# Start-up phase: layer-0 shift and scale products, their column reduction, the first modulation, and the order of the opening steps

A Trainium2 kernel in Tile, reviewed for correctness before it was run.

## The reference

~~~python
import math
import jax, jax.numpy as jnp
from jax import lax
import numpy as np
D_MODEL = 1024
BATCH = 1
SEQ = 256
DEPTH = 2
CTX_LEN = 256
GRID_W = 64
N_MIXERS = 2
N_HEADS = 8
HEAD_DIM = 64
V_DIM = 2 * HEAD_DIM
QK_WIDTH = N_HEADS * 2 * HEAD_DIM
V_WIDTH = N_HEADS * V_DIM
ROPE_THETA = 10000.0
ROPE_PAIRS = HEAD_DIM // 4
N_FOURIER_GROUPS = 4
FOURIER_GROUP = D_MODEL // N_FOURIER_GROUPS
D_FF = 2816
N_MOD = 9
Q_BLOCK = 128
EPS = 1e-6
N_ATTN_LAYERS = (DEPTH + N_MIXERS - 1) // N_MIXERS
N_FOURIER_LAYERS = DEPTH // N_MIXERS
kernel_name = "hybrid_diffattn_fnet_macaron_dit_block"
def rms_norm(x, g):
    x32 = x.astype(jnp.float32)
    y = x32 * lax.rsqrt(jnp.mean(x32 * x32, axis=-1, keepdims=True) + EPS)
    return (y * g.astype(jnp.float32)).astype(x.dtype)
def modulate(h, shift, scale):
    return h * (1 + scale) + shift
def swiglu(h, w_gu, w_d):
    g, u = jnp.split(h @ w_gu, 2, axis=-1)
    return (jax.nn.silu(g) * u) @ w_d
def ada_params(cond, w_mod, b_mod):
    m = jax.nn.silu(cond) @ w_mod + b_mod
    m = m.reshape(m.shape[:-1] + (N_MOD, 1, D_MODEL))
    return [m[..., k, :, :] for k in range(N_MOD)]
def axial_rope_tables(n_tokens):
    rows = n_tokens // GRID_W
    row = jnp.repeat(jnp.arange(rows, dtype=jnp.float32), GRID_W)
    col = jnp.tile(jnp.arange(GRID_W, dtype=jnp.float32), rows)
    inv_freq = ROPE_THETA ** (-(jnp.arange(ROPE_PAIRS, dtype=jnp.float32) / ROPE_PAIRS))
    ang = jnp.concatenate([row[:, None] * inv_freq, col[:, None] * inv_freq], axis=-1)
    ang = ang.reshape(n_tokens, 2, ROPE_PAIRS)
    return jnp.cos(ang), jnp.sin(ang)
def apply_axial_rope(t, cos, sin):
    shp = t.shape
    t = t.reshape(shp[:-1] + (2, 2, ROPE_PAIRS))
    t1, t2 = t[..., 0, :], t[..., 1, :]
    cs = cos.astype(t.dtype)[:, None, None]
    sn = sin.astype(t.dtype)[:, None, None]
    out = jnp.stack([t1 * cs - t2 * sn, t2 * cs + t1 * sn], axis=-2)
    return out.reshape(shp)
def diff_attn_core(q, k, v, lam):
    s = jnp.einsum('bqhcd,bkhcd->bhcqk', q.astype(jnp.float32), k.astype(jnp.float32))
    p = jax.nn.softmax(s * (1.0 / math.sqrt(HEAD_DIM)), axis=-1)
    a = p[:, :, 0] - lam * p[:, :, 1]
    return jnp.einsum('bhqk,bkhe->bqhe', a.astype(v.dtype), v)
def split_qkv(h, w_qkv):
    b, n, _ = h.shape
    qkv = h @ w_qkv
    q = qkv[..., :QK_WIDTH].reshape(b, n, N_HEADS, 2, HEAD_DIM)
    k = qkv[..., QK_WIDTH:2 * QK_WIDTH].reshape(b, n, N_HEADS, 2, HEAD_DIM)
    v = qkv[..., 2 * QK_WIDTH:].reshape(b, n, N_HEADS, V_DIM)
    return q, k, v
def diff_head_out(o, sub_g, w_o, lambda_init):
    b, n = o.shape[:2]
    o = rms_norm(o, sub_g) * (1.0 - lambda_init)
    return o.reshape(b, n, V_WIDTH) @ w_o
def diff_attention(hx, hy, w_qkv, w_o, q_g, k_g, lq1, lk1, lq2, lk2, sub_g,
                   lambda_init, cos, sin, with_ctx_queries):
    b, n, _ = hx.shape
    lam = (jnp.exp(jnp.sum(lq1.astype(jnp.float32) * lk1.astype(jnp.float32)))
           - jnp.exp(jnp.sum(lq2.astype(jnp.float32) * lk2.astype(jnp.float32)))
           + lambda_init)
    q, k, v = split_qkv(hx, w_qkv)
    q = apply_axial_rope(rms_norm(q, q_g), cos, sin)
    k = apply_axial_rope(rms_norm(k, k_g), cos, sin)
    qy, ky, vy = split_qkv(hy, w_qkv)
    ky = rms_norm(ky, k_g)
    keys = jnp.concatenate([ky, k], axis=1)
    vals = jnp.concatenate([vy, v], axis=1)
    nb = n // Q_BLOCK
    qb = q.reshape(b, nb, Q_BLOCK, N_HEADS, 2, HEAD_DIM).swapaxes(0, 1)
    ob = lax.map(lambda qq: diff_attn_core(qq, keys, vals, lam), qb)
    o = ob.swapaxes(0, 1).reshape(b, n, N_HEADS, V_DIM)
    out_x = diff_head_out(o, sub_g, w_o, lambda_init)
    out_y = None
    if with_ctx_queries:
        qy = rms_norm(qy, q_g)
        oy = diff_attn_core(qy, ky, vy, lam)
        out_y = diff_head_out(oy, sub_g, w_o, lambda_init)
    return out_x, out_y
def fourier_mix(h, w_f):
    b, n, d = h.shape
    hg = h.astype(jnp.float32).reshape(b, n, N_FOURIER_GROUPS, FOURIER_GROUP)
    f = jnp.fft.fft2(hg, axes=(1, 3), norm="ortho").real
    return f.reshape(b, n, d).astype(h.dtype) @ w_f
def setup_inputs(seed: int = 0) -> dict:
    key = jax.random.key(seed)
    ks = jax.random.split(key, 24)
    nrm = jax.random.normal
    f32 = jnp.float32
    NA, NF = N_ATTN_LAYERS, N_FOURIER_LAYERS
    return {
        "x": nrm(ks[0], (BATCH, SEQ, D_MODEL), f32),
        "c": nrm(ks[1], (BATCH, D_MODEL), f32),
        "ctx": nrm(ks[2], (BATCH, CTX_LEN, D_MODEL), f32),
        "c_ctx": nrm(ks[3], (D_MODEL,), f32),
        "norm_g": 1.0 + 0.05 * nrm(ks[4], (DEPTH, 3, D_MODEL), f32),
        "w_mod": 0.5 * nrm(ks[5], (DEPTH, D_MODEL, N_MOD * D_MODEL), f32) * D_MODEL ** -0.5,
        "b_mod": 0.01 * nrm(ks[6], (DEPTH, N_MOD * D_MODEL), f32),
        "ffn1_w_gu": nrm(ks[7], (DEPTH, D_MODEL, 2 * D_FF), f32) * D_MODEL ** -0.5,
        "ffn1_w_d": nrm(ks[8], (DEPTH, D_FF, D_MODEL), f32) * D_FF ** -0.5,
        "ffn2_w_gu": nrm(ks[9], (DEPTH, D_MODEL, 2 * D_FF), f32) * D_MODEL ** -0.5,
        "ffn2_w_d": nrm(ks[10], (DEPTH, D_FF, D_MODEL), f32) * D_FF ** -0.5,
        "attn_w_qkv": nrm(ks[11], (NA, D_MODEL, 2 * QK_WIDTH + V_WIDTH), f32) * D_MODEL ** -0.5,
        "attn_w_o": nrm(ks[12], (NA, V_WIDTH, D_MODEL), f32) * V_WIDTH ** -0.5,
        "attn_q_g": 1.0 + 0.05 * nrm(ks[13], (NA, HEAD_DIM), f32),
        "attn_k_g": 1.0 + 0.05 * nrm(ks[14], (NA, HEAD_DIM), f32),
        "attn_lam_q1": 0.1 * nrm(ks[15], (NA, HEAD_DIM), f32),
        "attn_lam_k1": 0.1 * nrm(ks[16], (NA, HEAD_DIM), f32),
        "attn_lam_q2": 0.1 * nrm(ks[17], (NA, HEAD_DIM), f32),
        "attn_lam_k2": 0.1 * nrm(ks[18], (NA, HEAD_DIM), f32),
        "attn_sub_g": 1.0 + 0.05 * nrm(ks[19], (NA, V_DIM), f32),
        "fourier_w": nrm(ks[20], (NF, D_MODEL, D_MODEL), f32) * D_MODEL ** -0.5,
    }
def reference(x, c, ctx, c_ctx, norm_g, w_mod, b_mod, ffn1_w_gu, ffn1_w_d, ffn2_w_gu,
              ffn2_w_d, attn_w_qkv, attn_w_o, attn_q_g, attn_k_g, attn_lam_q1, attn_lam_k1,
              attn_lam_q2, attn_lam_k2, attn_sub_g, fourier_w):
    n_lat = x.shape[1]
    cos, sin = axial_rope_tables(n_lat)
    y = ctx
    for i in range(DEPTH):
        kind = i % N_MIXERS
        ctx_needed_after = any(j % N_MIXERS == 0 for j in range(i + 1, DEPTH))
        ctx_in_layer = ctx_needed_after or kind == 0
        mx = ada_params(c, w_mod[i], b_mod[i])
        x = x + 0.5 * mx[2] * swiglu(modulate(rms_norm(x, norm_g[i, 0]), mx[0], mx[1]),
                                     ffn1_w_gu[i], ffn1_w_d[i])
        if ctx_in_layer:
            my = ada_params(c_ctx, w_mod[i], b_mod[i])
            y = y + 0.5 * my[2] * swiglu(modulate(rms_norm(y, norm_g[i, 0]), my[0], my[1]),
                                         ffn1_w_gu[i], ffn1_w_d[i])
        hx = modulate(rms_norm(x, norm_g[i, 1]), mx[3], mx[4])
        if kind == 0:
            a = i // N_MIXERS
            hy = modulate(rms_norm(y, norm_g[i, 1]), my[3], my[4])
            lambda_init = 0.8 - 0.6 * math.exp(-0.3 * i)
            ox, oy = diff_attention(hx, hy, attn_w_qkv[a], attn_w_o[a], attn_q_g[a],
                                    attn_k_g[a], attn_lam_q1[a], attn_lam_k1[a],
                                    attn_lam_q2[a], attn_lam_k2[a], attn_sub_g[a],
                                    lambda_init, cos, sin, ctx_needed_after)
            x = x + mx[5] * ox
            if ctx_needed_after:
                y = y + my[5] * oy
        else:
            f = i // N_MIXERS
            x = x + mx[5] * fourier_mix(hx, fourier_w[f])
            if ctx_needed_after:
                hy = modulate(rms_norm(y, norm_g[i, 1]), my[3], my[4])
                y = y + my[5] * fourier_mix(hy, fourier_w[f])
        x = x + 0.5 * mx[8] * swiglu(modulate(rms_norm(x, norm_g[i, 2]), mx[6], mx[7]),
                                     ffn2_w_gu[i], ffn2_w_d[i])
        if ctx_needed_after:
            y = y + 0.5 * my[8] * swiglu(modulate(rms_norm(y, norm_g[i, 2]), my[6], my[7]),
                                         ffn2_w_gu[i], ffn2_w_d[i])
    return x
_drawn_inputs = setup_inputs
def setup_inputs(seed=0):
    import zlib
    import numpy as np
    out = dict(_drawn_inputs(seed))
    spreads = {}
    factors = {'norm_g': 2.694,
     'b_mod': 3.318,
     'attn_q_g': 8.0,
     'attn_k_g': 8.0,
     'attn_lam_q1': 6.559,
     'attn_lam_k1': 8.0,
     'attn_lam_q2': 6.974,
     'attn_lam_k2': 8.0,
     'attn_sub_g': 4.837}
    for name, (base, spread) in spreads.items():
        noise = np.random.default_rng([zlib.crc32(name.encode()), seed]).standard_normal(out[name].shape)
        drawn = base * np.exp(spread * noise) if base else spread * noise
        out[name] = __import__('jax').numpy.asarray(drawn.astype(out[name].dtype))
    for name, factor in factors.items():
        out[name] = (out[name] * factor).astype(out[name].dtype)
    return out
~~~

## The kernel before

This version passed the check below.

~~~python
from contextlib import ExitStack, contextmanager, nullcontext
import concourse.bass as bass
import concourse.tile as tile
from concourse import mybir
from concourse.masks import make_identity
from concourse._compat import with_exitstack
F32 = mybir.dt.float32
F32R = mybir.dt.float32r
AF = mybir.ActivationFunctionType
ALU = mybir.AluOpType
AX = mybir.AxisListType
P = 128
D = 1024
KT = D // P
NT = 256
DFF = 2816
JT = DFF // P
JH = JT // 2
NH = 8
HD = 64
EPS = 1e-6
LAMBDA_INIT = 0.8 - 0.6 * 1.0
SLICES = ((0, 6), (6, 12), (12, 17), (17, 22))
START = "0 1 x0 x1 2 x2 3 x3 n 4 5 f0 f1 6 f2 7 g0 f3 g1 f4 c f5 f6 f7"
WARM = 12
XR_G = (1, 3, 5, 7)
ADA_SPLIT = 3
ROOM_GU0 = 5.1
ROOM_D0 = 2.2
ROOM1 = 0.75
ADA_FROM = 4
ADA0_FROM = 3
BASE = (0, 1, 2, 3, 5, 6, 8, 11, 12, 13, 15)
LAST = (0, 1, 2, 3, 4, 5, 6, 7, 8, 10, 12)
OFF = (1, 11, 20, 29)
FILL = "k0 q0 q1 k1 v0 q2 k2 v1 q3 k3 v2 v3 - - w"
PRE = 6
AHEAD = 60
URGENT = 200
PIECES = 4
NRAW = 3
NHI = 2
MORE0 = dict(raw=5)
MORE1 = dict(raw=1, whi=1, wlo=1)
MORE2 = dict(raw=1, whi=1, wlo=1)
C_COND = 0
C_NG = C_COND + 2 * KT
C_BM = C_NG + 6 * KT
C_SG = C_BM + 2 * 72
C_END = C_SG + 1
R_QG, R_KG, R_LQ1, R_LK1, R_LQ2, R_LK2 = range(0, 6 * HD, HD)
T_COS = 0
T_SIN = T_COS + 2 * HD
T_FD = T_SIN + 2 * HD
NFD = 258
T_TD = T_FD + 2 * NFD
T_END = T_TD + 2 * 3 * NT
@with_exitstack
def tile_kernel(ctx: ExitStack, tc, xyT, small, rows, tables, w_mod0, w_mod, w_gu, w_d0, w_d, w_qkv, w_o, w_f, out):
    nc = tc.nc
    V, S, G, PE = nc.vector, nc.scalar, nc.gpsimd, nc.tensor
    const = ctx.enter_context(tc.tile_pool(name="const", bufs=1))
    raws = ctx.enter_context(tc.tile_pool(name="raws", bufs=NRAW))
    whi = ctx.enter_context(tc.tile_pool(name="whi", bufs=NHI))
    wlo = ctx.enter_context(tc.tile_pool(name="wlo", bufs=NHI))
    work = ctx.enter_context(tc.tile_pool(name="work", bufs=2))
    tiny = ctx.enter_context(tc.tile_pool(name="tiny", bufs=4))
    psA = ctx.enter_context(tc.tile_pool(name="psA", bufs=2, space=bass.MemoryType.PSUM))
    psB = ctx.enter_context(tc.tile_pool(name="psB", bufs=2, space=bass.MemoryType.PSUM))
    psC = ctx.enter_context(tc.tile_pool(name="psC", bufs=2, space=bass.MemoryType.PSUM))
    def pB(name):
        return psB.tile([P, 512], F32, tag="psB", name=name)
    def pC(name):
        return psC.tile([P, 512], F32, tag="psC", name=name)
    def pA(name):
        return psA.tile([P, 2, 512], F32, tag="psA", name=name)
    def split(hi, lo, src):
        S.copy(hi, src)
        V.tensor_sub(lo, src, hi.bitcast(F32))
    class Ring:
        def __init__(self, pool, tag, dtype):
            self.base, self.tag, self.dtype = [pool] * pool_bufs[tag], tag, dtype
            self.extra, self.i = [], 0
        def tile(self, name):
            slots = self.base + self.extra
            pool = slots[self.i % len(slots)]
            self.i += 1
            return pool.tile([P, 2048], self.dtype, tag=self.tag, name=f"{self.tag}_{name}")
    pool_bufs = {"raw": NRAW, "whi": NHI, "wlo": NHI}
    rings = {"raw": Ring(raws, "raw", F32), "whi": Ring(whi, "whi", F32R), "wlo": Ring(wlo, "wlo", F32R)}
    @contextmanager
    def more_buffers(name, **counts):
        with ExitStack() as st:
            for tag, n in counts.items():
                pool = st.enter_context(tc.tile_pool(name=f"{name}_{tag}", bufs=n))
                rings[tag].extra = [pool] * n
                rings[tag].i = 0
            yield
            for tag in counts:
                rings[tag].extra = []
    def unit(ap, cols, name):
        with tc.high_priority(offset=AHEAD):
            raw = rings["raw"].tile(name)
            nc.sync.dma_start(raw[:, :cols], ap)
            hi, lo = rings["whi"].tile(name), rings["wlo"].tile(name)
            for i in range(PIECES):
                c = slice(i * cols // PIECES, (i + 1) * cols // PIECES)
                split(hi[:, c], lo[:, c], raw[:, c])
        return hi, lo
    def mm3(ps, sh, sl, mh, ml, start, stop):
        PE.matmul(ps, sh, mh, start=start, stop=False)
        PE.matmul(ps, sh, ml, start=False, stop=False)
        PE.matmul(ps, sl, mh, start=False, stop=stop)
    mhalf = const.tile([P, 8], F32, name="mhalf")
    V.memset(mhalf, -0.5)
    def rsqrt(y, v):
        G.tensor_tensor(y, v, mhalf[:, :v.shape[-1]], op=ALU.pow)
    sm = const.tile([P, C_END], F32, name="sm")
    nc.sync.dma_start(sm, small)
    xy = const.tile([P, KT, 2 * NT], F32, name="xy")
    ident = const.tile([P, P], F32, name="ident")
    make_identity(nc, ident)
    rw = const.tile([P, 2 * HD], F32, name="rw")
    G.dma_start(rw, rows[:, :2 * HD].partition_broadcast(P))
    ones = const.tile([P, P], F32, name="ones")
    V.memset(ones, 1.0)
    cs = const.tile([P, KT, 2], F32, name="cs")
    S.activation(cs, sm[:, C_COND:C_NG].rearrange("p (s k) -> p k s", s=2), AF.Silu)
    mod = const.tile([P, 2, 2, 9, KT], F32, name="mod")
    amul = const.tile([P, 2, 2, 3, KT], F32, name="amul")
    def first_products(dt, spool):
        raw = rings["raw"].tile(f"m0{dt}")
        nc.sync.dma_start(raw, w_mod0[dt])
        ps = pC(f"psr{dt}")
        for k in range(KT):
            PE.matmul(ps[:2, :256], cs[:, k, :], raw[:, k * 256:(k + 1) * 256], start=k == 0, stop=k == KT - 1)
        row = spool.tile([P, 256], F32, tag="row", name=f"mrow{dt}", bufs=4)
        S.copy(row[:2, :256], ps[:2, :256])
        return row
    bm1 = const.tile([P, KT], F32, name="bm1")
    V.tensor_scalar_add(bm1, sm[:, C_BM + KT:C_BM + 2 * KT], 1.0)
    def first_columns(dt, row):
        pt = pB(f"pst{dt}")
        for m in (1, 0):
            PE.matmul(pt[:, 2 * m:2 * m + 2], row[:2, m * P:(m + 1) * P], ident[:2, :2], start=True, stop=True)
        V.tensor_scalar(amul[:, 0, :, 0, dt], pt[:, 2:4], bm1[:, dt:dt + 1], sm[:, C_NG + dt:C_NG + dt + 1],
                        op0=ALU.add, op1=ALU.mult)
        V.tensor_scalar_add(mod[:, 0, :, 0, dt], pt[:, 0:2], sm[:, C_BM + dt:C_BM + dt + 1])
    def products(w, c, out_col, pool):
        junk = pool.tile([P, D], F32, tag="junk", name="junk")
        V.scalar_tensor_tensor(junk, w, 1.0, c, op0=ALU.mult, op1=ALU.mult, accum_out=out_col)
    cond_x = const.tile([P, D], F32, name="cond_x")
    def condition(sb, s):
        nc.sync.dma_start(sb, rows[:, 6 * HD + s * D:6 * HD + (s + 1) * D].partition_broadcast(P))
        S.activation(sb, sb, AF.Silu)
    def ada_steps(pool, todo, conds):
        for layer, m, streams in todo:
            col = tiny.tile([P, 2, KT], F32, tag="mcols", name=f"mcols_{layer}_{m}", bufs=2)
            for q in range(4):
                raw = rings["raw"].tile(f"m{layer}{m}{q}")
                nc.sync.dma_start(raw, w_mod[layer * 9 + m - 2, q])
                for i in range(2):
                    dt = 2 * q + i
                    for s in range(streams):
                        products(raw[:, i * D:(i + 1) * D], conds[s], col[:, s, dt:dt + 1], pool)
                if q == 3:
                    w = m // 3
                    b0 = C_BM + layer * 72 + m * KT
                    for s in range(streams):
                        V.tensor_add(mod[:, layer, s, m], col[:, s], sm[:, b0:b0 + KT])
                        if m % 3 == 1:
                            g0 = C_NG + (layer * 3 + w) * KT
                            V.scalar_tensor_tensor(amul[:, layer, s, w], mod[:, layer, s, m], 1.0, sm[:, g0:g0 + KT],
                                                   op0=ALU.add, op1=ALU.mult)
                        elif m % 3 == 2 and w != 1:
                            V.tensor_scalar_mul(mod[:, layer, s, m], mod[:, layer, s, m], 0.5)
                yield 2.3 * streams
    tails = {}
    def sumsq(acc, dt, sl, eng=G):
        if dt == 0:
            S.activation(acc[:, sl], xy[:, dt, sl], AF.Square)
            return
        sq = work.tile([P, 512], F32, tag="sq", name="sq")
        S.activation(sq[:, sl], xy[:, dt, sl], AF.Square)
        if dt == KT - 1:
            tails[sl.start] = sq
        else:
            eng.tensor_add(acc[:, sl], acc[:, sl], sq[:, sl])
    def rstd_cols(acc, sl, name):
        nt = (sl.stop - sl.start) // P
        ps = pB(f"ss_{name}")
        sq = tails.pop(sl.start)
        for t in range(nt):
            c = slice(sl.start + t * P, sl.start + (t + 1) * P)
            PE.matmul(ps[:, t:t + 1], acc[:, c], ones[:, 0:1], start=True, stop=False)
            PE.matmul(ps[:, t:t + 1], sq[:, c], ones[:, 0:1], start=False, stop=True)
        v = tiny.tile([P, nt], F32, tag="nv", name=f"nv_{name}", bufs=2)
        rc = tiny.tile([P, nt], F32, tag="rc", name=f"rc_{name}", bufs=2)
        V.tensor_scalar(v, ps[:, :nt], 1.0 / D, EPS, op0=ALU.mult, op1=ALU.add)
        rsqrt(rc, v)
        return rc
    def finish_rstd(acc, sl, name, r=None):
        n = sl.stop - sl.start
        with tc.high_priority(offset=URGENT):
            rc = rstd_cols(acc, sl, name)
            ps = pB(f"rb_{name}")
            for t in range(n // P):
                PE.matmul(ps[:, t * P:(t + 1) * P], rc[:, t:t + 1].to_broadcast([P, P]), ident, start=True, stop=True)
            if r is None:
                r = work.tile([P, NT], F32, tag="rstd", name=f"rstd_{name}", bufs=2)
            S.copy(r, ps[:, :n])
        return r
    def new_acc(name):
        return work.tile([P, 512], F32, tag="ssacc", name=f"ssacc_{name}", bufs=1)
    SX, SY = slice(0, NT), slice(NT, 2 * NT)
    xop_hi = const.tile([P, KT, 2 * NT], F32R, name="xop_hi")
    xop_lo = const.tile([P, KT, 2 * NT], F32R, name="xop_lo")
    def modulated(layer, w, s, r, dt):
        sl = (SX, SY)[s]
        h = work.tile([P, 512], F32, tag="hh", name="hmod")
        sh = mod[:, layer, s, 3 * w, dt:dt + 1]
        V.scalar_tensor_tensor(h[:, :NT], xy[:, dt, sl], amul[:, layer, s, w, dt:dt + 1], r, op0=ALU.mult, op1=ALU.mult)
        S.activation(xop_hi[:, dt, sl], h[:, :NT], AF.Identity, bias=sh)
        V.scalar_tensor_tensor(xop_lo[:, dt, sl], h[:, :NT], sh, xop_hi[:, dt, sl].bitcast(F32),
                               op0=ALU.add, op1=ALU.subtract)
    def scaled_shift(layer, w):
        sh = mod[:, layer, 0, 3 * w].unsqueeze(2).to_broadcast([P, KT, 2])
        split(xop_hi[:, :, NT:NT + 2], xop_lo[:, :, NT:NT + 2], sh)
    def scaled(layer, w, dt):
        a = amul[:, layer, 0, w, dt:dt + 1]
        S.activation(xop_hi[:, dt, :NT], xy[:, dt, :NT], AF.Copy, scale=a)
        V.scalar_tensor_tensor(xop_lo[:, dt, :NT], xy[:, dt, :NT], a, xop_hi[:, dt, :NT].bitcast(F32),
                               op0=ALU.mult, op1=ALU.subtract)
    def gate_up(layer, f, j, n, rstd, h_hi, h_lo, jj, fpool):
        nn = n if rstd is None else NT + 2
        hi, lo = (layer == f == 0 and early.pop(j, None)) or unit(w_gu[layer, f, j], 2048, f"gu{layer}{f}{j}")
        ps = pA(f"gu_{layer}_{f}_{j}")
        for part in range(2):
            for k in range(KT):
                c = k * 256 + part * P
                mm3(ps[:, part, :nn], hi[:, c:c + P], lo[:, c:c + P], xop_hi[:, k, :nn], xop_lo[:, k, :nn],
                    k == 0, k == KT - 1)
        sg = work.tile([P, 512], F32, tag="sg", name="sg")
        h = work.tile([P, 512], F32, tag="hh", name="hh")
        if rstd is None:
            S.activation(sg[:, :n], ps[:, 0, :n], AF.Silu)
            V.tensor_mul(h[:, :n], sg[:, :n], ps[:, 1, :n])
        else:
            shw = tiny.tile([P, 2], F32, tag="shw", name="shw")
            S.copy(shw, ps[:, :, NT])
            gu = fpool.tile([P, 2, NT], F32, tag="gus", name="gus", bufs=2)
            V.tensor_mul(gu, ps[:, :, :NT], rstd.unsqueeze(1).to_broadcast([P, 2, NT]))
            S.activation(sg[:, :n], gu[:, 0, :], AF.Silu, bias=shw[:, 0:1])
            V.scalar_tensor_tensor(h[:, :n], gu[:, 1, :], shw[:, 1:2], sg[:, :n], op0=ALU.add, op1=ALU.mult)
        split(h_hi[:, jj, :], h_lo[:, jj, :], h[:, :n])
    def down(layer, f, dt, sl, hi, lo, c0, h_hi, h_lo, cnt, even=None, urgent=False):
        n = sl.stop - sl.start
        ps = (even or pB, pC)[dt % 2](f"dn_{layer}_{f}_{dt}_{sl.start}")
        if even and dt % 2 == 0:
            ps = ps[:, 0]
        for jj in range(cnt):
            c = c0 + jj * P
            mm3(ps[:, :n], hi[:, c:c + P], lo[:, c:c + P], h_hi[:, jj, sl], h_lo[:, jj, sl], jj == 0, jj == cnt - 1)
        with tc.high_priority(offset=URGENT) if urgent else nullcontext():
            for s in range(2):
                so = (SX, SY)[s]
                if sl.start <= so.start and so.stop <= sl.stop:
                    V.scalar_tensor_tensor(xy[:, dt, so], ps[:, so.start - sl.start:so.stop - sl.start],
                                           mod[:, layer, s, 6 * f + 2, dt:dt + 1], xy[:, dt, so],
                                           op0=ALU.mult, op1=ALU.add)
    def ffn(layer, f, rstd, fpool, after, step):
        for half in range(2):
            h_hi = fpool.tile([P, JH, NT], F32R, tag="h_hi", name=f"h_hi_{layer}_{f}_{half}")
            h_lo = fpool.tile([P, JH, NT], F32R, tag="h_lo", name=f"h_lo_{layer}_{f}_{half}")
            for jj in range(JH):
                gate_up(layer, f, half * JH + jj, NT, rstd, h_hi, h_lo, jj, fpool)
                if f == 0 or half * JH + jj >= ADA_FROM:
                    step(ROOM1)
            for dt in range(KT):
                hi, lo = unit(w_d[layer * 2 + f - 1, half, dt], JH * P, f"d{layer}{f}{half}{dt}")
                down(layer, f, dt, SX, hi, lo, 0, h_hi, h_lo, JH, None, half == 1)
                if half == 1:
                    after(dt)
                step(ROOM1)
    class Steps:
        def __init__(self, gen):
            self.gen, self.due = gen, 0.0
        def __call__(self, room):
            self.due += room
            while self.due > 0:
                cost = next(self.gen, None)
                if cost is None:
                    return
                self.due -= cost
        def rest(self):
            for _ in self.gen:
                pass
    nlam = const.tile([P, 1], F32, name="nlam")
    sgl = const.tile([P, 1], F32, name="sgl")
    rt = const.tile([P, 2, 2, 2, HD], F32, name="rt")
    def attention_tables():
        tb = rings["raw"].tile("tb")
        G.dma_start(tb[:, :T_FD], tables[:, :T_FD])
        G.dma_start(tb[:, T_FD:T_FD + 4 * HD], rows[:, 2 * HD:6 * HD].partition_broadcast(P))
        lt = tiny.tile([P, 2], F32, tag="lt", name="lt", bufs=2)
        for i, (a, b) in enumerate(((R_LQ1, R_LK1), (R_LQ2, R_LK2))):
            pr = work.tile([P, 512], F32, tag="hh", name="lam_pr")
            a, b = (T_FD - 2 * HD + c for c in (a, b))
            V.tensor_mul(pr[:, :HD], tb[:, a:a + HD], tb[:, b:b + HD])
            V.reduce_sum(lt[:, i:i + 1], pr[:, :HD], axis=AX.X)
        le = tiny.tile([P, 2], F32, tag="le", name="le", bufs=2)
        S.activation(le, lt, AF.Exp)
        V.scalar_tensor_tensor(nlam, le[:, 1:2], -LAMBDA_INIT, le[:, 0:1], op0=ALU.add, op1=ALU.subtract)
        V.tensor_scalar_mul(sgl, sm[:, C_SG:C_SG + 1], 1.0 - LAMBDA_INIT)
        for i, gcol in enumerate((R_QG, R_KG)):
            gv = rw[:, gcol:gcol + HD]
            g4 = gv.rearrange("p (a b e) -> p a b e", a=2, b=2)
            for t in range(2):
                V.tensor_mul(rt[:, i, 0, t], tb[:, T_COS + t * HD:T_COS + (t + 1) * HD], gv)
                sn = tb[:, T_SIN + t * HD:T_SIN + (t + 1) * HD].rearrange("p (a b e) -> p a b e", a=2, b=2)
                o4 = rt[:, i, 1, t].rearrange("p (a b e) -> p a b e", a=2, b=2)
                for b in range(2):
                    V.tensor_mul(o4[:, :, b, :], sn[:, :, b, :], g4[:, :, 1 - b, :])
    acc = new_acc("l0f0")
    early = {}
    apool = tc.tile_pool(name="ada0", bufs=1)
    apool_ = apool.__enter__()
    conds = [cond_x, apool_.tile([P, D], F32, name="cond_y")]
    with tc.tile_pool(name="start", bufs=1) as spool, more_buffers("x0", **MORE0):
        def finish(dt):
            with tc.high_priority(offset=URGENT):
                first_columns(dt, begun[dt])
                h = work.tile([P, 512], F32, tag="hh", name="hmod")
                for s, sl in enumerate((SX, SY)):
                    a, sh = amul[:, 0, s, 0, dt:dt + 1], mod[:, 0, s, 0, dt:dt + 1]
                    V.tensor_scalar(h[:, sl], xr[:, dt, sl], a, sh, op0=ALU.mult, op1=ALU.add)
                split(xop_hi[:, dt], xop_lo[:, dt], h)
        xr = spool.tile([P, KT, 2 * NT], F32, name="xr")
        rstd0 = spool.tile([P, 2 * NT], F32, name="rstd0")
        pw = pA("warm")
        for _ in range(WARM):
            PE.matmul(pw[:, 0, :P], ones, ones, start=True, stop=True)
        begun = {}
        for what in START.split():
            if what == "c":
                for s in range(2):
                    condition(conds[s], s)
            elif what[0] == "x":
                i = 2 * int(what[1:])
                nc.sync.dma_start(xy[:, i:i + 2], xyT[:, i:i + 2])
            elif what == "n":
                for i in range(KT):
                    sumsq(acc, i, slice(0, 2 * NT), V)
                finish_rstd(acc, slice(0, 2 * NT), "l0f0", rstd0)
                for i in range(KT):
                    (V, G)[i in XR_G].tensor_mul(xr[:, i], xy[:, i], rstd0)
            elif what[0] == "g":
                early[int(what[1:])] = unit(w_gu[0, 0, int(what[1:])], 2048, f"gu00{what[1:]}")
            elif what[0] == "f":
                finish(int(what[1:]))
            else:
                begun[int(what)] = first_products(int(what), spool)
    acc = new_acc("l0a")
    with more_buffers("x1", **MORE1), tc.tile_pool(name="f00", bufs=1) as fpool:
        def beside0():
            yield from ada_steps(apool_, [(0, m, 2) for m in (2, 3, 4)] + [(0, 5, 1)], conds)
            attention_tables()
            yield 1.5
            yield from ada_steps(apool_, [(0, m, 1) for m in (6, 7, 8)] + [(1, m, 1) for m in range(ADA_SPLIT)], conds)
        steps = Steps(beside0())
        for i, (a, b) in enumerate(SLICES):
            cnt = b - a
            h_hi = fpool.tile([P, 6, 2 * NT], F32R, tag="h_hi", name=f"h_hi_0{i}")
            h_lo = fpool.tile([P, 6, 2 * NT], F32R, tag="h_lo", name=f"h_lo_0{i}")
            for jj in range(cnt):
                gate_up(0, 0, a + jj, 2 * NT, None, h_hi, h_lo, jj, fpool)
                if a + jj >= ADA0_FROM:
                    steps(ROOM_GU0)
            last = i == len(SLICES) - 1
            units = []
            for u in range(4):
                cols = 2 * cnt * P
                src = w_d0[u, 2 * P * a * P:2 * P * b * P].rearrange("(p c) -> p c", p=P)
                units.append(unit(src, cols, f"d0{i}{u}"))
                if last and u == 2:
                    continue
                for sl in ((SY, SX) if last and u == 3 else (slice(0, 2 * NT),)):
                    for uu in ((2, 3) if last and u == 3 else (u,)):
                        hi, lo = units[uu]
                        for d2 in range(2):
                            dt = 2 * uu + d2
                            down(0, 0, dt, sl, hi, lo, d2 * cnt * P, h_hi, h_lo, cnt, pA if sl is SX else None, last)
                            if last:
                                with tc.high_priority(offset=URGENT):
                                    sumsq(acc, dt, sl)
                    if last and u == 3:
                        r1 = finish_rstd(acc, sl, f"l0a{sl.start}")
                        with tc.high_priority(offset=URGENT):
                            for dt in range(KT):
                                modulated(0, 1, sl.start // NT, r1, dt)
                if not last:
                    steps(ROOM_D0)
        steps.rest()
    apool.__exit__(None, None, None)
    with tc.tile_pool(name="att", bufs=1) as ap1, tc.tile_pool(name="att2", bufs=2) as ap2:
        def project(c, toks, evac):
            hi, lo = unit(w_qkv[c], 2048, f"qkv{c}")
            for b in range(len(toks) // 2):
                ps = pC(f"pj_{c}{b}").rearrange("p (t n) -> p t n", t=2)
                for i in range(2):
                    t = toks[2 * b + i]
                    tsl = slice(t * P, (t + 1) * P)
                    for k in range(KT):
                        wh, wl = hi[:, k * 256:(k + 1) * 256], lo[:, k * 256:(k + 1) * 256]
                        xh, xl = xop_hi[:, k, tsl], xop_lo[:, k, tsl]
                        PE.matmul(ps[:, i], xh, wh, start=k == 0, stop=False)
                        PE.matmul(ps[:, i], xh, wl, start=False, stop=False)
                        PE.matmul(ps[:, i], xl, wh, start=False, stop=k == KT - 1)
                    if i == 1:
                        evac(b, ps)
                    yield 1
        def head_scale(ps, mean, name):
            v = tiny.tile([P, 8], F32, tag="qv", name=f"qv{name}")
            r = tiny.tile([P, 8], F32, tag="qr", name=f"qr{name}")
            sq = work.tile([P, 512], F32, tag="sq", name="qsq")
            S.activation(sq, ps.rearrange("p t n -> p (t n)"), AF.Square)
            V.reduce_sum(v, sq.rearrange("p (c e) -> p c e", e=HD), axis=AX.X)
            V.tensor_scalar(v, v, mean / HD, EPS * mean, op0=ALU.mult, op1=ALU.add)
            rsqrt(r, v)
            return r
        def rotate(dst, ps, which):
            p4 = ps.rearrange("p t (c e) -> p t c e", e=HD)
            for t in range(2):
                V.tensor_mul(dst[:, t], p4[:, t], rt[:, which, 0, t].unsqueeze(1).to_broadcast([P, 4, HD]))
            m2 = work.tile([P, 512], F32, tag="sg", name="rot")
            for t in range(2):
                p5 = p4[:, t].rearrange("p c (a b e) -> p c a b e", a=2, b=2)
                o5 = m2[:, t * 256:(t + 1) * 256].rearrange("p (c a b e) -> p c a b e", c=4, a=2, b=2)
                sn = rt[:, which, 1, t].rearrange("p (a b e) -> p a b e", a=2, b=2)
                for b in range(2):
                    V.tensor_mul(o5[:, :, :, b, :], p5[:, :, :, 1 - b, :],
                                 sn[:, :, b, :].unsqueeze(1).to_broadcast([P, 4, 2, 16]))
            d = dst.rearrange("p t c e -> p (t c e)")
            G.tensor_add(d, d, m2)
        KTOK = (2, 3, 0, 1)
        krs, qrs, vals = [None] * 4, [None] * 4, [None] * 4
        def project_k(g):
            kr = ap2.tile([P, 4, 4, HD], F32, name=f"kr{g}", tag="kr", bufs=1)
            krs[g] = kr
            def k_evac(b, ps):
                r = head_scale(ps, 1.0, f"k{g}{b}")
                k3 = kr[:, 2 * b:2 * b + 2].rearrange("p t c e -> p (t c) e")
                if b == 0:
                    V.tensor_mul(k3, ps.rearrange("p t (c e) -> p (t c) e", e=HD),
                                 rw[:, R_KG:R_KG + HD].unsqueeze(1).to_broadcast([P, 8, HD]))
                else:
                    rotate(kr[:, 2:4], ps, 1)
                G.tensor_mul(k3, k3, r.unsqueeze(2).to_broadcast([P, 8, HD]))
            yield from project(4 + g, KTOK, k_evac)
        def project_q(g):
            qr = ap2.tile([P, 2, 4, HD], F32, name=f"qr{g}", tag="qr", bufs=1)
            qrs[g] = qr
            def q_evac(b, ps):
                r = head_scale(ps, float(HD), f"q{g}")
                rotate(qr, ps, 0)
                q3 = qr.rearrange("p t c e -> p (t c) e")
                G.tensor_mul(q3, q3, r.unsqueeze(2).to_broadcast([P, 8, HD]))
            yield from project(g, (0, 1), q_evac)
        def project_v(g):
            v_hi = ap2.tile([P, 4, 256], F32R, name=f"v_hi{g}", tag="v_hi", bufs=1)
            v_lo = ap2.tile([P, 4, 256], F32R, name=f"v_lo{g}", tag="v_lo", bufs=1)
            vals[g] = v_hi, v_lo
            yield from project(8 + g, KTOK, lambda b, ps: split(v_hi[:, 2 * b:2 * b + 2], v_lo[:, 2 * b:2 * b + 2], ps))
        on_hi = ap1.tile([P, NH, NT], F32R, name="on_hi")
        on_lo = ap1.tile([P, NH, NT], F32R, name="on_lo")
        def attend(g):
            kr, qr = krs[g], qrs[g]
            def transposed(src, ntok, h, nm):
                ps = pB(f"{nm}T{g}{h}")
                for t in range(ntok):
                    PE.transpose(ps[:, t * P:(t + 1) * P], src[:, t, 2 * h:2 * h + 2].rearrange("p c e -> p (c e)"),
                                 ident)
                hi = ap2.tile([P, ntok * P], F32R, tag=f"{nm}_hi", name=f"{nm}_hi{g}{h}")
                lo = ap2.tile([P, ntok * P], F32R, tag=f"{nm}_lo", name=f"{nm}_lo{g}{h}")
                split(hi, lo, ps[:, :ntok * P])
                return hi, lo
            s0 = tiny.tile([P, 2, 2], F32, tag="s0", name=f"s0{g}", bufs=2)
            def scores(h, qt):
                k_hi, k_lo, q_hi, q_lo = kq[h]
                sl = slice(qt * P, (qt + 1) * P)
                ps = pA(f"s{g}{h}{qt}")
                for i, (qo, ko) in enumerate(((q_hi, k_hi), (q_hi, k_lo), (q_lo, k_hi))):
                    for c in range(2):
                        cp = slice(c * HD, (c + 1) * HD)
                        PE.matmul(ps[:, c], qo[cp, sl], ko[cp, :], start=i == 0, stop=i == 2)
                mx = tiny.tile([P, 2], F32, tag="mx", name="mx")
                V.reduce_max(mx, ps, axis=AX.X, negate=True)
                p = ap2.tile([P, 2, 512], F32, tag="p", name="p", bufs=2)
                s1 = tiny.tile([P, 1], F32, tag="s1", name="s1")
                sums = (s0[:, h, qt:qt + 1], s1)
                for c in (1, 0):
                    S.activation(p[:, c], ps[:, c], AF.Exp, bias=mx[:, c:c + 1], accum_out=sums[c])
                r1_ = tiny.tile([P, 1], F32, tag="r1", name="r1", bufs=2)
                V.reciprocal(r1_, s1)
                V.tensor_scalar(r1_, r1_, sums[0], nlam, op0=ALU.mult, op1=ALU.mult)
                V.scalar_tensor_tensor(p[:, 0], p[:, 1], r1_, p[:, 0], op0=ALU.mult, op1=ALU.add)
                return p
            def weights_t(h, qt, p, a):
                sl = slice(qt * P, (qt + 1) * P)
                ps = pB(f"aT{g}{h}{qt}")
                for kt in range(4):
                    PE.transpose(ps[:, kt * P:(kt + 1) * P], p[:, 0, kt * P:(kt + 1) * P], ident)
                split(a[0][:, :, sl], a[1][:, :, sl], ps.rearrange("p (k q) -> p k q", q=P))
            def new_a():
                return [ap2.tile([P, 4, NT], F32R, tag=t, name=t) for t in ("a_hi", "a_lo")]
            def values(h, a, pso):
                v_hi, v_lo = vals[g]
                es = slice(h * P, (h + 1) * P)
                for kt in range(4):
                    mm3(pso[:, h * NT:(h + 1) * NT], v_hi[:, kt, es], v_lo[:, kt, es], a[0][:, kt, :], a[1][:, kt, :],
                        kt == 0, kt == 3)
            kq = []
            for h in range(2):
                kq.append((*transposed(kr, 4, h, "k"), *transposed(qr, 2, h, "q")))
                yield
            p00 = scores(0, 0)
            yield
            p01 = scores(0, 1)
            yield
            a = new_a()
            weights_t(0, 0, p00, a)
            p10 = scores(1, 0)
            yield
            weights_t(0, 1, p01, a)
            p11 = scores(1, 1)
            yield
            b = new_a()
            weights_t(1, 0, p10, b)
            yield
            pso = pB(f"o{g}")
            values(0, a, pso)
            weights_t(1, 1, p11, b)
            yield
            values(1, b, pso)
            yield
            oT = work.tile([P, 512], F32, tag="hh", name="oT")
            sq = work.tile([P, 512], F32, tag="sq", name="osq")
            S.activation(sq, pso, AF.Square)
            S.copy(oT, pso)
            psn = pB(f"on{g}")
            for i in range(4):
                PE.matmul(psn[:, i:i + 1], sq[:, i * P:(i + 1) * P], ones[:, 0:1], start=True, stop=True)
            s0f = s0.rearrange("p h t -> p (h t)")
            ov = tiny.tile([P, 4], F32, tag="ov", name="ov", bufs=2)
            orr = tiny.tile([P, 4], F32, tag="orr", name="orr", bufs=2)
            V.scalar_tensor_tensor(ov, s0f, EPS, s0f, op0=ALU.mult, op1=ALU.mult)
            V.scalar_tensor_tensor(ov, psn[:, :4], 1.0 / P, ov, op0=ALU.mult, op1=ALU.add)
            rsqrt(orr, ov)
            yield
            psr = pB(f"or{g}")
            for i in range(4):
                PE.matmul(psr[:, i * P:(i + 1) * P], orr[:, i:i + 1].to_broadcast([P, P]), ident, start=True, stop=True)
            V.scalar_tensor_tensor(oT, oT, sgl, psr, op0=ALU.mult, op1=ALU.mult)
            o3 = oT.rearrange("p (h n) -> p h n", h=2)
            split(on_hi[:, 2 * g:2 * g + 2], on_lo[:, 2 * g:2 * g + 2], o3)
        def wo(c0, h0, nh, each):
            starts = list(range(c0, c0 + KT * nh * P, 2048))
            units = []
            for dt in range(KT):
                ps = (pC if nh == 6 else (pB, pC)[dt % 2])(f"wo{c0}{dt}")
                for h in range(nh):
                    blk = dt * nh + h
                    while len(units) <= min(blk // 16 + 1, len(starts) - 1):
                        c = starts[len(units)]
                        units.append(unit(w_o[:, c:c + 2048], 2048, f"wo{c}"))
                    hi, lo = units[blk // 16]
                    c = blk % 16 * P
                    mm3(ps[:, :NT], hi[:, c:c + P], lo[:, c:c + P], on_hi[:, h0 + h], on_lo[:, h0 + h],
                        h == 0, h == nh - 1)
                with tc.high_priority(offset=URGENT) if nh == 2 else nullcontext():
                    V.scalar_tensor_tensor(xy[:, dt, :NT], ps[:, :NT], mod[:, 0, 0, 5, dt:dt + 1], xy[:, dt, :NT],
                                           op0=ALU.mult, op1=ALU.add)
                    each(dt)
                yield
        acc = new_acc("l0f1")
        def last(dt):
            scaled(0, 2, dt)
            sumsq(acc, dt, SX)
        def fill():
            kinds = {"k": project_k, "q": project_q, "v": project_v}
            for what in FILL.split():
                if what == "-":
                    yield
                elif what == "w":
                    yield from wo(0, 0, 6, lambda dt: None)
                else:
                    yield from kinds[what[0]](int(what[1]))
        filler = fill()
        tasks = [None] * 4
        for slot in range(-PRE, 60):
            for g in range(4):
                when = LAST if g == 3 else BASE
                for _ in range(when.count(slot - OFF[g])):
                    if tasks[g] is None:
                        tasks[g] = attend(g)
                    next(tasks[g], None)
            next(filler, None)
        for _ in filler:
            pass
        scaled_shift(0, 2)
        for _ in wo(KT * 6 * P, 6, 2, last):
            pass
    def run_ffn(layer, f, acc, fpool, nxt, step):
        r = finish_rstd(acc, SX, f"l{layer}f{f}")
        acc2 = new_acc(f"after{layer}{f}")
        def after(dt):
            if dt == 0 and nxt[1] != 1:
                scaled_shift(*nxt)
            with tc.high_priority(offset=URGENT):
                scaled(*nxt, dt)
                sumsq(acc2, dt, SX)
        ffn(layer, f, r, fpool, after, step)
        return acc2
    tables_pool = ctx.enter_context(tc.tile_pool(name="four", bufs=1))
    fd_hi = tables_pool.tile([P, 2, NFD], F32R, name="fd_hi")
    fd_lo = tables_pool.tile([P, 2, NFD], F32R, name="fd_lo")
    td_hi = tables_pool.tile([P, 2, 3, NT], F32R, name="td_hi")
    td_lo = tables_pool.tile([P, 2, 3, NT], F32R, name="td_lo")
    sf_hi = tables_pool.tile([P, 2, 4], F32R, name="sf_hi")
    sf_lo = tables_pool.tile([P, 2, 4], F32R, name="sf_lo")
    fsh = tables_pool.tile([P, 2, 4], F32, name="fsh")
    cols = ((1, NFD // 2 + 1, 2), (0, NFD // 2, 1))
    def fourier_tables():
        for hi, lo, c, n, a in ((fd_hi, fd_lo, T_FD, NFD, 2), (td_hi, td_lo, T_TD, NT, 6)):
            raw = rings["raw"].tile(f"tab{c}")
            nc.sync.dma_start(raw[:, :a * n], tables[:, c:c + a * n])
            split(hi.rearrange("p a b -> p (a b)") if a == 2 else hi.rearrange("p a b c -> p (a b c)"),
                  lo.rearrange("p a b -> p (a b)") if a == 2 else lo.rearrange("p a b c -> p (a b c)"), raw[:, :a * n])
    def fourier_shift():
        split(sf_hi, sf_lo, mod[:, 1, 0, 3].rearrange("p (g k) -> p k g", k=2))
        psc = pB("fshift")
        for i, (c0, _, _) in enumerate(cols):
            for kk in range(2):
                mm3(psc[:, 4 * i:4 * i + 4], fd_hi[:, kk, c0:c0 + P], fd_lo[:, kk, c0:c0 + P],
                    sf_hi[:, kk], sf_lo[:, kk], kk == 0, kk == 1)
        V.tensor_scalar_mul(fsh, psc[:, :8].rearrange("p (i g) -> p i g", i=2), 16.0)
    with more_buffers("x2", **MORE2), tc.tile_pool(name="f01", bufs=1) as fpool, \
            tc.tile_pool(name="ada1", bufs=1) as apool:
        def beside():
            yield from ada_steps(apool, [(1, m, 1) for m in range(ADA_SPLIT, 9)], [cond_x])
            fourier_tables()
            yield 3.0
            fourier_shift()
            yield 1.0
        steps = Steps(beside())
        acc = run_ffn(0, 1, acc, fpool, (1, 0), steps)
        acc = run_ffn(1, 0, acc, fpool, (1, 1), steps)
        steps.rest()
    with tc.tile_pool(name="fou", bufs=1) as fp:
        f_hi = fp.tile([P, 4, 2, NT], F32R, name="f_hi")
        f_lo = fp.tile([P, 4, 2, NT], F32R, name="f_lo")
        rc = rstd_cols(acc, SX, "l1m")
        for g in range(4):
            z_hi = fp.tile([P, 2, NFD], F32R, tag="z_hi", name="z_hi", bufs=2)
            z_lo = fp.tile([P, 2, NFD], F32R, tag="z_lo", name="z_lo", bufs=2)
            for t in range(2):
                ps = (pB, pC)[t](f"z{g}{t}")
                tsl = slice(t * P, (t + 1) * P)
                for kk in range(2):
                    mm3(ps[:, :NFD], xop_hi[:, 2 * g + kk, tsl], xop_lo[:, 2 * g + kk, tsl],
                        fd_hi[:, kk], fd_lo[:, kk], kk == 0, kk == 1)
                S.activation(z_hi[:, t], ps[:, :NFD], AF.Copy, scale=rc[:, t:t + 1])
                V.scalar_tensor_tensor(z_lo[:, t], ps[:, :NFD], rc[:, t:t + 1], z_hi[:, t].bitcast(F32),
                                       op0=ALU.mult, op1=ALU.subtract)
            ps = pA(f"f{g}")
            for i, (c0, s0_, sg_) in enumerate(cols):
                for t in range(2):
                    mm3(ps[:, i, :NT], z_hi[:, t, c0:c0 + P], z_lo[:, t, c0:c0 + P],
                        td_hi[:, t, 0], td_lo[:, t, 0], t == 0, False)
                for t in range(2):
                    mm3(ps[:, i, :NT], z_hi[:, t, s0_:s0_ + P], z_lo[:, t, s0_:s0_ + P],
                        td_hi[:, t, sg_], td_lo[:, t, sg_], False, t == 1)
            V.tensor_add(ps[:, :, 0], ps[:, :, 0], fsh[:, :, g])
            split(f_hi[:, g], f_lo[:, g], ps[:, :, :NT])
        acc = new_acc("l1f1")
        scaled_shift(1, 2)
        for u in range(4):
            hi, lo = unit(w_f[u], 2048, f"wf{u}")
            for d2 in range(2):
                dt = u * 2 + d2
                ps = pB(f"wf{dt}")
                for k in range(8):
                    c = k * 256 + d2 * P
                    mm3(ps[:, :NT], hi[:, c:c + P], lo[:, c:c + P], f_hi[:, k // 2, k % 2], f_lo[:, k // 2, k % 2],
                        k == 0, k == 7)
                with tc.high_priority(offset=URGENT):
                    V.scalar_tensor_tensor(xy[:, dt, :NT], ps[:, :NT], mod[:, 1, 0, 5, dt:dt + 1], xy[:, dt, :NT],
                                           op0=ALU.mult, op1=ALU.add)
                    scaled(1, 2, dt)
                    sumsq(acc, dt, SX)
    with more_buffers("x4", **MORE2), tc.tile_pool(name="f11", bufs=1) as fpool:
        r = finish_rstd(acc, SX, "l1f1")
        ffn(1, 1, r, fpool, lambda dt: nc.sync.dma_start(out[:, dt, :], xy[:, dt, :NT]), lambda room: None)
def _tables():
    import numpy as np
    f32 = np.float32
    pairs = HD // 4
    row = np.repeat(np.arange(NT // 64, dtype=f32), 64)
    col = np.tile(np.arange(64, dtype=f32), NT // 64)
    inv = f32(10000.0) ** (-(np.arange(pairs, dtype=f32) / f32(pairs)))
    inv = inv.astype(f32)
    ang = np.stack([row[:, None] * inv, col[:, None] * inv], axis=1).astype(f32)
    cos, sin = np.cos(ang), np.sin(ang)
    cosx = np.stack([cos, cos], axis=2).reshape(NT, HD)
    sinx = np.stack([-sin, sin], axis=2).reshape(NT, HD)
    n = np.arange(NT)
    ang = 2.0 * np.pi * (np.outer(n, n) % NT) / NT
    c, s = np.cos(ang) / 16.0, np.sin(ang) / 16.0
    order = [128] + list(range(1, 128)) + [0]
    zero = np.zeros((NT, 1))
    fd = np.concatenate([c[:, order], zero, s[:, 1:128], zero], axis=1)
    td = np.stack([c, s, -s], axis=1)
    def part(a):
        return a.reshape(2, P, -1).transpose(1, 0, 2).reshape(P, -1)
    return np.concatenate([part(cosx), part(sinx), part(fd), part(td)], axis=1).astype(f32)
def kernel(x, c, ctx, c_ctx, norm_g, w_mod, b_mod, ffn1_w_gu, ffn1_w_d, ffn2_w_gu, ffn2_w_d, attn_w_qkv, attn_w_o,
           attn_q_g, attn_k_g, attn_lam_q1, attn_lam_k1, attn_lam_q2, attn_lam_k2, attn_sub_g, fourier_w):
    import numpy as np
    import concourse.bacc as bacc
    from concourse.bass_utils import run_bass_kernel_spmd
    A = np.asarray
    cat, con = np.concatenate, np.ascontiguousarray
    def ptile(a):
        a = A(a).reshape(-1, KT, P)
        return a.transpose(2, 0, 1).reshape(P, -1)
    xy = cat([A(x)[0], A(ctx)[0]], axis=0).T.reshape(KT, P, 2 * NT).transpose(1, 0, 2)
    small = cat([ptile(A(c)[0]), ptile(c_ctx), ptile(norm_g), A(b_mod).reshape(2, 72, P).transpose(2, 0, 1).reshape(P, -1),
                 A(attn_sub_g)[0].reshape(P, 1)], axis=1)
    rows = cat([A(v)[0] for v in (attn_q_g, attn_k_g, attn_lam_q1, attn_lam_k1, attn_lam_q2, attn_lam_k2)]
               + [A(c)[0], A(c_ctx)])[None]
    wm = A(w_mod).reshape(2, KT, P, 9, KT, P)
    wm0 = wm[0, :, :, :2]
    wm0 = wm0.transpose(3, 1, 0, 2, 4).reshape(KT, P, 2048)
    wmr = wm.transpose(0, 3, 4, 5, 1, 2).reshape(18, 4, 2, P, D)[2:].transpose(0, 1, 3, 2, 4).reshape(16, 4, P, 2048)
    gu = np.stack([A(ffn1_w_gu), A(ffn2_w_gu)], axis=1)
    gu = gu.reshape(2, 2, KT, P, 2, JT, P).transpose(0, 1, 5, 3, 2, 4, 6).reshape(2, 2, JT, P, 2048)
    wd = np.stack([A(ffn1_w_d), A(ffn2_w_d)], axis=1)
    wd0 = wd[0, 0].reshape(JT, P, 4, 2, P)
    wd0 = cat([wd0[a:b].transpose(2, 1, 3, 0, 4).reshape(4, -1) for a, b in SLICES], axis=1)
    wd = wd.reshape(4, 2, JH, P, KT, P)[1:].transpose(0, 1, 4, 3, 2, 5).reshape(3, 2, KT, P, JH * P)
    wq = A(attn_w_qkv)[0].reshape(KT, P, 12, 256).transpose(2, 1, 0, 3).reshape(12, P, 2048)
    wo = A(attn_w_o)[0].reshape(NH, P, KT, P)
    wo = cat([wo[:6].transpose(1, 2, 0, 3).reshape(P, -1), wo[6:].transpose(1, 2, 0, 3).reshape(P, -1)], axis=1)
    order = []
    for g in range(4):
        order += [g * 256 + i for i in [*range(1, 128), 0]]
        order += [g * 256 + i for i in [128, *range(255, 128, -1)]]
    wf = A(fourier_w)[0][order].reshape(KT, P, 4, 256).transpose(2, 1, 0, 3).reshape(4, P, 2048)
    ins = {"xyT": xy, "small": small, "rows": rows, "tables": _tables(), "w_mod0": wm0, "w_mod": wmr, "w_gu": gu,
           "w_d0": wd0, "w_d": wd,
           "w_qkv": wq, "w_o": wo, "w_f": wf}
    nc = bacc.Bacc("TRN2", target_bir_lowering=False, num_devices=1)
    arrays, args = {}, []
    for name, a in ins.items():
        a = con(a)
        arrays[f"in_{name}"] = a
        args.append(nc.dram_tensor(f"in_{name}", a.shape, mybir.dt.from_np(a.dtype), kind="ExternalInput").ap())
    args.append(nc.dram_tensor("out_t", (P, KT, NT), F32, kind="ExternalOutput").ap())
    with tile.TileContext(nc, schedule_with_timeline_sim=True) as tc:
        tile_kernel(tc, *args)
    r = run_bass_kernel_spmd(nc, [arrays], core_ids=[0])
    o = r.results[0]["out_t"]
    return con(o.transpose(2, 1, 0).reshape(1, NT, D))
~~~

## The change

The first modulation products used two of the tensor array's 128 columns for eight serial matmuls per chunk. The change pads the condition vectors to 32 columns and spreads the eight contraction chunks over the four 32-column tiles of the array, two per tile, so that matmuls in different tiles can overlap. A selector matrix with four ones per column then adds the four partial sums in the same matmul that turns the row into columns. Half of the first modulation moves to the Scalar engine, and the opening order is rearranged to bring in `x` and the first gate/up weights earlier.

~~~diff
--- before.py
+++ after.py
@@ -20,9 +20,9 @@
 HD = 64
 EPS = 1e-6
 LAMBDA_INIT = 0.8 - 0.6 * 1.0
 SLICES = ((0, 6), (6, 12), (12, 17), (17, 22))
-START = "0 1 x0 x1 2 x2 3 x3 n 4 5 f0 f1 6 f2 7 g0 f3 g1 f4 c f5 f6 f7"
+START = "0 x0 1 x1 2 x2 3 x3 n 4 g0 f0 5 f1 f2 6 f3 f4 7 g1 f5 c f6 f7"
 WARM = 12
 XR_G = (1, 3, 5, 7)
 ADA_SPLIT = 3
 ROOM_GU0 = 5.1
@@ -123,27 +123,33 @@
     rw = const.tile([P, 2 * HD], F32, name="rw")
     G.dma_start(rw, rows[:, :2 * HD].partition_broadcast(P))
     ones = const.tile([P, P], F32, name="ones")
     V.memset(ones, 1.0)
-    cs = const.tile([P, KT, 2], F32, name="cs")
-    S.activation(cs, sm[:, C_COND:C_NG].rearrange("p (s k) -> p k s", s=2), AF.Silu)
+    cs = const.tile([P, KT, 32], F32, name="cs")
+    G.memset(cs, 0.0)
+    S.activation(cs[:, :, :2], sm[:, C_COND:C_NG].rearrange("p (s k) -> p k s", s=2), AF.Silu)
+    sel = const.tile([P, 2], F32, name="sel")
+    V.tensor_add(sel, ident[:, 0:2], ident[:, 32:34])
+    for q in (64, 96):
+        V.tensor_add(sel, sel, ident[:, q:q + 2])
     mod = const.tile([P, 2, 2, 9, KT], F32, name="mod")
     amul = const.tile([P, 2, 2, 3, KT], F32, name="amul")
     def first_products(dt, spool):
         raw = rings["raw"].tile(f"m0{dt}")
         nc.sync.dma_start(raw, w_mod0[dt])
         ps = pC(f"psr{dt}")
         for k in range(KT):
-            PE.matmul(ps[:2, :256], cs[:, k, :], raw[:, k * 256:(k + 1) * 256], start=k == 0, stop=k == KT - 1)
+            q = k % 4 * 32
+            PE.matmul(ps[q:q + 32, :256], cs[:, k, :], raw[:, k * 256:(k + 1) * 256], start=k < 4, stop=k >= 4)
         row = spool.tile([P, 256], F32, tag="row", name=f"mrow{dt}", bufs=4)
-        S.copy(row[:2, :256], ps[:2, :256])
+        S.copy(row, ps[:, :256])
         return row
     bm1 = const.tile([P, KT], F32, name="bm1")
     V.tensor_scalar_add(bm1, sm[:, C_BM + KT:C_BM + 2 * KT], 1.0)
     def first_columns(dt, row):
         pt = pB(f"pst{dt}")
         for m in (1, 0):
-            PE.matmul(pt[:, 2 * m:2 * m + 2], row[:2, m * P:(m + 1) * P], ident[:2, :2], start=True, stop=True)
+            PE.matmul(pt[:, 2 * m:2 * m + 2], row[:, m * P:(m + 1) * P], sel, start=True, stop=True)
         V.tensor_scalar(amul[:, 0, :, 0, dt], pt[:, 2:4], bm1[:, dt:dt + 1], sm[:, C_NG + dt:C_NG + dt + 1],
                         op0=ALU.add, op1=ALU.mult)
         V.tensor_scalar_add(mod[:, 0, :, 0, dt], pt[:, 0:2], sm[:, C_BM + dt:C_BM + dt + 1])
     def products(w, c, out_col, pool):
@@ -332,9 +338,12 @@
                 first_columns(dt, begun[dt])
                 h = work.tile([P, 512], F32, tag="hh", name="hmod")
                 for s, sl in enumerate((SX, SY)):
                     a, sh = amul[:, 0, s, 0, dt:dt + 1], mod[:, 0, s, 0, dt:dt + 1]
-                    V.tensor_scalar(h[:, sl], xr[:, dt, sl], a, sh, op0=ALU.mult, op1=ALU.add)
+                    if s == 0:
+                        S.activation(h[:, sl], xr[:, dt, sl], AF.Identity, scale=a, bias=sh)
+                    else:
+                        V.tensor_scalar(h[:, sl], xr[:, dt, sl], a, sh, op0=ALU.mult, op1=ALU.add)
                 split(xop_hi[:, dt], xop_lo[:, dt], h)
         xr = spool.tile([P, KT, 2 * NT], F32, name="xr")
         rstd0 = spool.tile([P, 2 * NT], F32, name="rstd0")
         pw = pA("warm")
~~~

## The check

The check is the build for the chip, then a run in the instruction-level simulator with its race detector on. The run must end, and the outputs must be finite and agree with the reference within bounds. The ways it can end:

A. it passes
B. a data race: two accesses to the same memory (SBUF, PSUM or DRAM) that nothing orders, a PSUM bank conflict among them
C. a semaphore race: a wait that different increments can meet, or an increment or clear that is not ordered with a wait and can change what the wait sees
D. deadlock or hang: instructions wait on each other for ever, whether the build finds the cycle, the simulator stops, or the run times out
E. NaN or inf turns up in an output or on the way
F. wrong values: finite, but they differ from the reference by more than the check allows
G. a read of memory that was never written or still holds another tile's data, or an access out of bounds
H. the build refuses the kernel: no space, an operand or instruction that the hardware rules do not allow, or a check of the builder such as low-precision accumulation
I. the chip stops the program with an error

## The review, before the run

**PSUM groups in `first_products` (least trusted).** `q = k % 4 * 32` gives bases 0, 32, 64, 96, then the same again. `start=k < 4` opens one group per quadrant and `stop=k >= 4` closes it, so each quadrant gets exactly one opening and one accumulating matmul.

Four groups are open at once in one bank. This is sound only if a start clears written-bits per bank and quadrant. The Trainium skill, "PSUM — Partial Sum Buffer", states exactly that and calls groups in different quadrants independent. Had the clear covered the whole bank, chunks 0, 1 and 2 would be overwritten instead of added to.

Program order on the tensor engine puts k=4 after k=0 in quadrant 0.

**Tile position.** The operands are K=128, M=32, with outputs at 0/32/64/96. The skill's "TensorE: Matmul & The Clock Gate" allows those column starts, taken from the output's start partition. Both operands are plain F32, not F32R, so the full column group that float32r forces does not apply.

No earlier code here writes a matmul at a nonzero output partition. `scores` already uses row base 64 without naming a tile position. A builder that rejects base 96 is the remaining doubt.

**Uninitialised reads.** `S.copy(row, ps[:, :256])` now reads all 128 partitions. The four quadrants write 4 × 32 partitions × 256 columns, so all of it is written.

The stationary operand `cs[:, k, :]` is fully defined. `G.memset(cs, 0.0)` covers it, then the Silu writes `[:, :, :2]`. The two writes overlap on one tile, so the framework orders them. Padding rows of PSUM become exact zeros.

**Selector.** `sel` sums `ident` columns 0:2, 32:34, 64:66 and 96:98, so `sel[p, s]` is 1 where p % 32 == s. `row[:, m*P:(m+1)*P].T @ sel` therefore adds the four partial sums for stream s. The shape [128, 2] matches `pt[:, 2*m:2*m+2]`. The second start clears bits, not data, as before. Only the fp32 summation order changes.

**Modulation.** `S.activation(..., AF.Identity, scale=a, bias=sh)` computes a·x+sh, the same as the vector form. `a` and `sh` are [P,1] F32. Scalar writes columns 0–255 of `h` and Vector writes 256–511. `split` reads both through tracked dependencies.

**Slots under the new `START`.**
- `row` has 4 buffers. Product 4 precedes `f0`, so row 4's copy waits for row 0, which `first_columns(0)` releases. That step needs only row 0, `sel` and a psB bank. The old order began both 4 and 5 before `f0`, a tighter case that passed.
- psC has 2 banks. Product 4 may hold one while it waits, but `f0` and `finish_rstd` use psB, so there is no cycle.
- Raw ring, 3 + 5 slots: m00–m02 take the base slots; m03, m04, gu0, m05, m06 take the extra five; m07 and gu1 reuse the slots of m00 and m01. Those wait only on matmuls of earlier products.
- whi and wlo have 2 buffers each, and only g0 and g1 take them in this phase. `early` still holds 0 and 1, and every product precedes its own `f`.

**SBUF space.** `cs` grows from 64 to 1024 bytes per partition and `sel` takes a padded 32, so about 992 more. By count, the tightest phase (`x2` + `f01` + `ada1` + `four`) goes from about 206,270 to 207,260 bytes. The start phase reaches about 207,100. The skill's "SBUF — State Buffer" gives about 208 KiB usable (212,992), so roughly 5.7 KB remain.

**Races.** All new tiles come from pools with tracked accesses, and no manual semaphores are added. The PSUM copy waits for all eight matmuls. Column tiles write disjoint partitions from one engine.

**Numerics.** All stays F32, and zero times finite weights adds nothing.

Chances: A 0.78, B 0.02, C 0.01, D 0.04, E 0.01, F 0.04, G 0.02, H 0.07, I 0.01.

Forecast: A.

## The result

The version passed the check. It also gave the right result on a Trainium2 chip.

## Which parts matter

Each of these was run through the same check:

- the change without its part at lines 136 to 138 (from `PE.matmul(ps[:2, :256], cs[:, k, :], raw[:, k * 256:(k + 1) * 256], st`) of the kernel before: was refused by the build ("AssertionError: matmul output partition dimension mismatch: expected 32 (lhsT free dimension), but got 2 /   line 778, in kernel: tile_kernel(tc, *args) /   line 370, in tile_kernel: begun[int(what)] = first_products(int(what), spool)")
- the change without its part at lines 145 to 145 (from `PE.matmul(pt[:, 2 * m:2 * m + 2], row[:2, m * P:(m + 1) * P], ident[:2`) of the kernel before: gave wrong values ("output 0 (1, 256, 1024): relative error 7.964e-01 (under 2e-2 is asked for); farthest at (0, 99, 658): 0.4098697304725647 for -13.418850898742676")

## Why

**Four accumulation groups in one bank.** `q = k % 4 * 32` gives 0, 32, 64, 96, 0, 32, 64, 96 for k = 0 to 7. `start=k < 4` opens a group once in each quadrant, and the second visit (k = 4 to 7) accumulates and closes it. No quadrant is opened twice.

Opening a group clears written-bits only in the quadrants that its output touches, as the review sets out. The opening at k = 1 therefore leaves the sum begun at k = 0 alone. All eight matmuls run on one engine, and k = 4 comes later in the code and writes the same region as k = 0, so the tracked dependency keeps it after k = 0.

A slip such as `start=k == 0` would leave quadrants 1 to 3 without an opening matmul. They could then add onto whatever the reused `psC` slot held (not run).

**Padding.** Each matmul writes 32 partitions, of which two carry data. `G.memset(cs, 0.0)` precedes the Silu into `cs[:, :, :2]`, so the other 30 columns of the stationary operand are zeros.

The zeros in `sel` would not protect against a missing memset. Without it the matmuls would read columns of `cs` that were never written (not run).

The 4 × 32 rows cover everything that `S.copy(row, ps[:, :256])` reads.

The 32-wide operand also ties the output slice to it. With the old matmul and copy lines kept beside the new `cs`, the build refused: "expected 32 (lhsT free dimension), but got 2".

**Adding the partial sums.** After the change, each quadrant holds two of the eight chunks. `sel[p, s]` is 1 where p % 32 equals s, because it sums `ident` columns 0:2, 32:34, 64:66 and 96:98. `row[:, m * P:(m + 1) * P]` against `sel` therefore gives the full sum for stream s.

The run with the old line, `row[:2, ...]` against `ident[:2, :2]`, decides this place. It reads only quadrant 0, so it sees chunks 0 and 4. It gave "relative error 7.964e-01 (under 2e-2 is asked for)". The values stayed finite and nothing else complained, so this fault shows only against the reference.

**Slots under the new `START`.** The tag `row` has four slots. Products 0 to 3 fill them. In code order product 4 comes before `f0`, so the copy into row 4 waits for row 0, which the matmuls of `first_columns(0)` release.

Those matmuls need row 0, `sel` and a `psB` slot, and nothing that product 4 makes. Product 5 before `f1` has the same shape, with row 1. Products 6 and 7 come after `f2` and `f3`.

The raw ring has eight slots for ten tiles. The ninth (`m07`) and tenth (`gu1`) take the slots of `m00` and `m01`, whose readers are earlier matmuls.

**Shared modulation.** `S.activation(h[:, sl], ..., AF.Identity, scale=a, bias=sh)` and `V.tensor_scalar` write disjoint halves of `h`. `split` then reads all of `h` after both, through tracked dependencies. Both forms compute a·x + sh.

**Not settled.** The new `START` order and the move of half the modulation to the Scalar engine were not run apart from the rest. No run shows how close the SBUF count comes to the limit, and none shows whether the four column tiles really overlap or save time.

## On a chip

A simulator pass alone would leave open whether the hardware clears written-bits per quadrant as the simulator does, and whether column tiles may share a bank. The reported run on a Trainium2 chip gave the right result, so both held there. Speed on the chip is covered by nothing shown.

## The review in hindsight

The forecast was right. The deciding step was the count under "PSUM groups in `first_products`", which found "exactly one opening and one accumulating matmul" per quadrant and tied it to the per-quadrant clear. The check of `sel` named the other condition, and the run without the new reduction line confirms that it carries the result.

The doubt left open under "Tile position", a builder that "rejects base 96", was closed by the build. It was fair to hold, since no earlier matmul here writes at a nonzero output partition.

One small gap: the `row` slots were worked out only for product 4 before `f0`. Product 5 before `f1` waits in the same way and was not mentioned, though the same argument covers it. The SBUF totals for whole phases were given without the addends, so a reader has to recount them from the code; the build's acceptance agrees with them but does not show the margin.

## What to carry to other kernels

When a contraction is spread over column tiles of the tensor array, count the opening and accumulating matmuls per bank and quadrant, not per bank. Then check that the consumer adds every quadrant: a consumer left reading only the first gives finite, wrong values and no other complaint, as the run with the old reduction line shows. When an operand is padded to a full tile, widen the output slice with it, and see that the padding is written before use.
